# A change to a kernel

A Trainium2 kernel in raw Bass. Each change is traced through the code before it is run; then its result is given, and at the end why.

## The inputs

From the reference program:

~~~python
D_MODEL = 1024
BATCH = 1
SEQ = 256
DEPTH = 2
CHUNK = 64
N_MIXERS = 2
N_A_LAYERS = (DEPTH + 1) // 2
N_B_LAYERS = DEPTH // 2
EPS = 1e-6
RET_HEADS = 4
RET_QK_DIM = D_MODEL // RET_HEADS
RET_V_DIM = 2 * RET_QK_DIM
RET_V_WIDTH = RET_HEADS * RET_V_DIM
RET_IN_WIDTH = 2 * D_MODEL + 2 * RET_V_WIDTH
ROPE_BASE = 10000.0
SGU_BLOCK = 128
SGU_GROUPS = 8
SGU_FFN = 6 * D_MODEL
SGU_HALF = SGU_FFN // 2
SGU_GROUP_DIM = SGU_HALF // SGU_GROUPS
PEER_HEADS = 8
PEER_NKEYS = 128
PEER_EXPERTS = PEER_NKEYS * PEER_NKEYS
PEER_KEY_DIM = 256
PEER_HALF = PEER_KEY_DIM // 2
PEER_TOPK = 16
PEER_TOKEN_BLOCK = 128
DEPTH_2 = 1
MEM_LEN = 256
ATT_WIDTH = D_MODEL // 2
HEAD_DIM = 64
N_ATT_HEADS = ATT_WIDTH // HEAD_DIM
CONV_WIDTH = D_MODEL - ATT_WIDTH
CONV_K = 3
DILATED_PATTERNS = ((128, 1), (512, 4), (2048, 16))
N_MEM_HEADS = 4
MEM_HEAD_DIM = D_MODEL // N_MEM_HEADS
D_FF = 4 * D_MODEL
NORM_EPS = 1e-6
NEG_INF = -1e30
IN_COLS = 3 * ATT_WIDTH + 3 * CONV_WIDTH
def setup_inputs(seed=0):
    out = dict(first_inputs(seed))
    for name, value in second_inputs(seed + 1).items():
        if name != "x":
            out[name + "_2"] = value
    return out
def setup_inputs(seed=0):
    import zlib
    import numpy as np
    out = dict(_drawn_inputs(seed))
    spreads = {}
    factors = {'sgu_b_in': 4.619,
     'sgu_ln_g': 4.043,
     'sgu_ln_b': 7.774,
     'g_mix_2': 3.757,
     'g_attn_out_2': 8.0,
     'g_conv_out_2': 8.0,
     'g_xattn_2': 8.0,
     'g_mem_2': 8.0,
     'g_mlp_2': 4.993,
     'g_final_2': 2.736}
    for name, (base, spread) in spreads.items():
        noise = np.random.default_rng([zlib.crc32(name.encode()), seed]).standard_normal(out[name].shape)
        drawn = base * np.exp(spread * noise) if base else spread * noise
        out[name] = __import__('jax').numpy.asarray(drawn.astype(out[name].dtype))
    for name, factor in factors.items():
        out[name] = (out[name] * factor).astype(out[name].dtype)
    return out
~~~

## The kernel

This version passes the check below. Parts that the changes do not touch are left out, as marked.

~~~python
import collections
from contextlib import ExitStack
import numpy as np
import concourse.bass as bass
from concourse import mybir
F32 = mybir.dt.float32
F32R = mybir.dt.float32r
BF16 = mybir.dt.bfloat16
I32 = mybir.dt.int32
U32 = mybir.dt.uint32
ALU = mybir.AluOpType
ACT = mybir.ActivationFunctionType
AX_X = mybir.AxisListType.X
P = 128
D = 1024
S = 256
TT = S // P
KD = D // P
EPS = 1e-6
CHUNK = 64
RET_HEADS = 4
# ... lines 22 to 56 left out
def matrices(w):
    out = [(("ret_in",), w["ret_w_in"][0], 8, range(12)), (("ret_out",), w["ret_w_out"][0], 16, range(2)),
            (("query", 0), w["peer_w_query"][0], 8, range(4)),
            (("sgu_v",), w["sgu_w_in"][0], 8, range(6, 12)), (("sgu_u",), w["sgu_w_in"][0], 8, range(6)),
# ... lines 61 to 68 left out
    order = list(range(kt // BK))
    return order[::-1] if mat == ("w_out",) else order
def pick_slots():
    opened = [{0: (0, 1, 2, 3, 4, 6, 7), OPEN_AT: (5, 8, 9)}, {0: (0, 1, 2, 3, 4, 6, 7), OPEN_AT: (5,), OPEN_LOW_AT: (8, 9)}]
    at, before, held = [], [], {}
    for l in range(2):
        free, row, old = collections.deque(), [], []
        for s in range(TT * PICKS):
            free.extendleft(reversed(opened[l].get(s, ())))
            slot = free.popleft()
            free.append(slot)
            row.append(slot)
            old.append(held.get(slot))
            held[slot] = l * TT * PICKS + s
        at.append(row)
        before.append(old)
# ... lines 85 to 97 stand in the diff
            held[place[-1]] = v * KD + k
    return place, before
def numbered(names):
    return {name: i for i, name in enumerate(names)}
def sums_in_order():
    out = [("ret_in", c) for c in range(12)] + [("ret_y", h) for h in range(RET_HEADS)] + [("ret_out", c) for c in range(2)]
    out += [("query", 0, c) for c in range(4)] + [("peer", 0, t) for t in range(TT)]
    out += [("sgu_v", c) for c in range(6)] + [("sgu_u", c) for c in range(6)] + [("sgu_out", c) for c in range(2)]
# ... lines 106 to 112 left out
def small_in_order():
    def turned(n):
        return [("hT", n, t, g) for t in range(TT) for g in range(2)]
    def mods(*vs):
        return [("mod", v, half) for v in vs for half in range(2)]
    out = mods(0, 1) + turned(0) + mods(2, 3, 4, 5) + [("ret_s", h) for h in range(RET_HEADS)] + [("ygT", b) for b in range(8)] + mods(6, 7)
# ... lines 119 to 134 left out
def two_blocks(nc, w, out):
    MATS = matrices(w)
    blocks, first_block_of = [], {}
# ... lines 138 to 143 left out
    SMALL = small_in_order()
# ... lines 145 to 158 left out
    ADA_AT, ADA_BEFORE = ada_places()
    with ExitStack() as ctx:
        def sb(name, shape, dt=F32):
            return ctx.enter_context(nc.sbuf_tensor(name, shape, dt))
        def sem(name):
            return ctx.enter_context(nc.semaphore(name))
        mod_base = (nc.sbuf_base + 31) // 32 * 32
        mod = sb("mod", [P, 2, 3, D])
        ring_base = (nc.sbuf_base + 31) // 32 * 32
        ring = sb("ring", [P, R, BK, BN])
        arena_base = (nc.sbuf_base + 31) // 32 * 32
        ARENA = 24832
        arena = sb("arena", [P, ARENA])
# ... lines 172 to 174 left out
        x = sb("x", [P, TT, D])
        gain_base = (nc.sbuf_base + 31) // 32 * 32
        gain = sb("gain", [P, 2, D])
        ident = sb("ident", [P, P])
        ones = sb("ones", [P, P])
        junk = sb("junk", [P, D], BF16)
# ... lines 181 to 186 left out
        hs = hp[0]
        col = sb("col", [P, 113])
        def at(name, offset, *shape, dt=F32):
            assert offset + int(np.prod(shape)) <= ARENA, name
# ... lines 191 to 198 stand in the diff
        r_sT, r_decay = at("r_sT", 16384, RET_HEADS, 384), at("r_decay", 17920, RET_HEADS, 384)
        r_cos, r_sin, r_tmp = at("r_cos", 19456, S), at("r_sin", 19712, S), at("r_tmp", 22528, 2, 512)
        r_turn, r_int = at("r_turn", 23552, S), at("r_int", 23808, S, dt=I32)
        r_pos, r_ang = at("r_pos", 24064, S, dt=I32), at("r_ang", 24320, S)
        p_s, p_qT, p_keysT = at("p_s", 4096, TT, 2048), at("p_qT", 18432, 2, 4, S), at("p_keysT", 20480, 16, P)
        arena_rows = [at(f"uv{i}", 8192 + 2048 * i, 2, D) for i in range(6)]
        low_rows = [at(f"uv_low{i}", 2048 * i, 2, D) for i in range(2)]
        high_rows = [nc.alloc_sbuf_tensor_at(f"uv_high{i}", [P, 2, D], F32, offset=high_base + 8192 * (2 + i))[:] for i in range(2)]
        uv_rows = arena_rows + high_rows + low_rows
        p_h = nc.alloc_sbuf_tensor_at("p_h", [P, TT, D], F32, offset=gain_base)[:]
        p_tmp = at("p_tmp", 4096, D)
# ... lines 210 to 217 left out
        p_iota, p_diag = col[:, 97:113], at("p_diag", 24160, DIAGS, P)
        s_u, s_v, s_h = at("s_u", 4096, CU, S), at("s_v", 10240, TT, HALF), at("s_h", 10240, TT, D)
# ... lines 220 to 223 left out
        m_h = nc.alloc_sbuf_tensor_at("m_h", [P, TT, D], F32, offset=mod_base)[:]
        m_kT = nc.alloc_sbuf_tensor_at("m_kT", [P, KD, S], F32, offset=mod_base + 8192)[:]
        m_v = nc.alloc_sbuf_tensor_at("m_v", [P, TT, D], F32, offset=mod_base)[:]
        m_row_gain = nc.alloc_sbuf_tensor_at("m_row_gain", [P, D], F32, offset=mod_base + 8192)[:]
        b_h = at("b_h", 4096, TT, D)
# ... lines 229 to 231 left out
        b_mT = (at("b_m_high", 12296, KD, S, dt=F32R), at("b_m_low", 14344, KD, S, dt=F32R))
# ... lines 233 to 235 left out
        n_qT, n_p, n_pT = at("n_qT", 6144, KD, S), at("n_p", 8192, 2, TT, S), at("n_pT", 9216, 2, TT, S)
        n_oT = (at("n_o_high", 10240, KD, S, dt=F32R), at("n_o_low", 12288, KD, S, dt=F32R))
# ... lines 238 to 241 left out
        w_in = [sem(f"w_in{i}") for i in range(R)]
        w_high, w_low = sem("w_high"), sem("w_low")
        t_high = sem("t_high")
        w_used = sem("w_used")
        sum_ready = sem("sum_ready")
        sum_taken = [sem(f"sum_taken{i}") for i in range(3)]
        small_ready = sem("small_ready")
        small_taken = [sem(f"small_taken{i}") for i in range(2)]
        x_in, c_in, cst_in, bias_in = sem("x_in"), sem("c_in"), sem("cst_in"), sem("bias_in")
        rope_in, decay_in = sem("rope_in"), sem("decay_in")
        gain_in = [sem("gain_in0"), sem("gain_in1")]
# ... lines 253 to 260 stand in the diff
        rope_ang, rope_raw, rope_ready = sem("rope_ang"), sem("rope_raw"), sem("rope_ready")
        scores_ready = sem("scores_ready")
        y_sq, y_ms, y_root, yg_ready = sem("y_sq"), sem("y_ms"), sem("y_root"), sem("yg_ready")
        keys_in = sem("keys_in")
        best_ready, exp_ready, idx_ready = sem("best_ready"), sem("exp_ready"), sem("idx_ready")
        uv_in = [sem(f"uv_in{i}") for i in range(ROW_SLOTS)]
        dot_ready, diag_ready, uv_used = sem("dot_ready"), sem("diag_ready"), sem("uv_used")
        choice_step = sem("choice_step")
        sgu_in, ws_in, ws_zero = sem("sgu_in"), sem("ws_in"), sem("ws_zero")
        v_raw, v_gelu, v_ms, v_root, v_ready = (sem(n) for n in ("v_raw", "v_gelu", "v_ms", "v_root", "v_ready"))
        us_ready, us_done = sem("us_ready"), sem("us_done")
        mem_in, hyb_in = sem("mem_in"), sem("hyb_in")
        sq_ready, cms_ready, croot_ready, mcv_ready = sem("sq_ready"), sem("cms_ready"), sem("croot_ready"), sem("mcv_ready")
        smax_ready, e_ready, p_ready = sem("smax_ready"), sem("e_ready"), sem("p_ready")
        arow_ready = sem("arow_ready")
        relu_ready, a_ready, a_low = sem("relu_ready"), sem("a_ready"), sem("a_low")
        out_ready, out_done = sem("out_ready"), sem("out_done")
        dve_step, act_step, pool_step = sem("dve_step"), sem("act_step"), sem("pool_step")
        conv_in_ready = sem("conv_in_ready")
        def own(eng, step):
            count, pending = [0], {}
            def did(ins, signal=step, value=None):
                if signal is step:
                    count[0] += 1
                    value = count[0]
                ins.then_inc(signal, 1)
                pending[signal.name] = (signal, value)
            def settle():
                for signal, value in pending.values():
                    eng.wait_ge(signal, value)
                pending.clear()
            return did, settle
        def wait_block_free(eng, old):
            if old in ends_sum:
                which, value = ends_sum[old]
                eng.wait_ge(kv_ready if which == "kv" else sum_ready, value)
            else:
                eng.wait_ge(w_used, old + 1 - sum(e <= old for e in ends_sum))
# ... lines 299 to 303 left out
        def taken_small(name):
            i = SMALL[name]
# ... lines 306 to 308 left out
        def small_of(name):
            return small[SMALL[name] % 2]
        kv_pair = (SUM[("peer", 1, 1)] + 1) % 3
        landed = {}
        loads = [0] * ROW_SLOTS
        for l in range(2):
# ... lines 315 to 330 stand in the diff
            return mod[:, part // 3, part % 3, :]
        def wait_mod(eng, v):
            for half in range(2):
                eng.wait_ge(*taken_small(("mod", v, half)))
        block = ctx.enter_context(nc.Block())
        bc = lambda ap, shape: ap.broadcast_to(shape)
# ... lines 337 to 347 stand in the diff
                    wait_block_free(sp, i - R)
                sp.dma_start(ring[:, i % R], blocks[i]).then_inc(w_in[i % R], 16)
            sp.wait_ge(out_ready, 1)
            sp.dma_start(out[0].rearrange("(t p) d -> p t d", p=P), b_h[:, :, :]).then_inc(out_done, 16)
            sp.wait_ge(out_done, 16)
        @block.gpsimd
        def _(pool):
            def load_gain(n, row):
                if n >= 2:
                    pool.wait_ge(gain_used, n - 1)
                pool.dma_start(gain[:, n % 2, :], bc(row, [P, D])).then_inc(gain_in[n % 2], 16)
            def gathers(l):
                for s in range(TT * PICKS):
                    if s % TOPK == 0:
                        pool.wait_ge(idx_ready, l * UNITS + s // TOPK + 1)
                    if s == OPEN_AT:
                        pool.wait_ge(small_ready, SMALL[("scores", l, 3, TT - 1)] + 1)
# ... lines 365 to 368 left out
                    if SLOT_BEFORE[l][s] is not None:
# ... lines 370 to 374 left out
            def convolution():
# ... lines 376 to 378 left out
                for q in range(4):
                    did(G.tensor_scalar(b_cv[:, q, :], b_uT[:, q, 0:S], col[:, 84 + q:85 + q], None, ALU.mult))
                settle()
                for tap in (1, 2):
                    for q in range(4):
                        did(G.tensor_scalar(b_sq[:, q, :], b_uT[:, q, tap:tap + S],
                                            col[:, 84 + 4 * tap + q:85 + 4 * tap + q], None, ALU.mult))
                    settle()
                    did(G.tensor_tensor(b_cv, b_cv, b_sq, ALU.add))
# ... lines 388 to 393 left out
            gain_rows = {v: w["norm_mix" if part == 1 else "norm_ffn"][l:l + 1] for v, (l, part) in enumerate(MODS) if part in (1, 4)}
            def load_gain_and_bias(v):
                l, part = MODS[v]
                if v in gain_rows:
                    n = sorted(gain_rows).index(v)
# ... lines 399 to 415 stand in the diff
            pool.dma_start(s_vbias, bc(w["sgu_b_in"][0:1, HALF:2 * HALF], [P, HALF])).then_inc(sgu_in, 16)
            pool.dma_start(s_bs.rearrange("p g i -> p (g i)"), bc(w["sgu_b_s"].rearrange("a g i -> a (g i)"), [P, GROUPS * P])).then_inc(sgu_in, 16)
            modulation_rows(range(8, 12))
            pool.wait_ge(x_ready, NORM[3] + 1)
            pool.dma_start(m_h, w["mem_2"][0].rearrange("(t p) d -> p t d", p=P)).then_inc(mem_in, 16)
            pool.dma_start(m_row_gain, bc(w["g_mem_2"].rearrange("(a d) -> a d", a=1), [P, D])).then_inc(mem_gain_in, 16)
            gathers(1)
            pool.wait_ge(dot_ready, 2 * TT * PICKS)
            rows = (w["norm_final"], w["g_mix_2"], w["g_xattn_2"], w["g_mlp_2"], w["g_final_2"])
            for n, row in enumerate(rows):
# ... lines 426 to 428 left out
                if n == 1:
                    pool.wait_ge(x_ready, NORM[4] + 1)
                    pool.dma_start(b_mask, w["att_mask"]).then_inc(hyb_in, 16)
                    pool.dma_start(b_many, w["att_many"]).then_inc(hyb_in, 16)
                    pool.dma_start(b_ga, bc(w["g_attn_out_2"].rearrange("(a d) -> a d", a=1), [P, 512])).then_inc(hyb_in, 16)
        @block.tensor
        def _(pe):
# ... lines 436 to 439 left out
            def open_small(name):
                i = SMALL[name]
# ... lines 442 to 448 left out
            def rows_product(name, mat, n, lhs, kt, before=None):
# ... lines 450 to 452 left out
                for step, kb in enumerate(order):
                    if before:
                        before(kb)
                    high, low = split(first_block_of[mat + (n,)] + step)
# ... lines 457 to 465 left out
            def columns_product(name, mat, n, rhs, kt=KD, before=None, parts=None):
                parts = range(kt // BK) if parts is None else parts
# ... lines 468 to 470 left out
                for kb in parts:
                    if before:
                        before(kb)
                    i = first_block_of[mat + (n,)] + kb
                    high, low = split(i)
                    for nt in range(4):
                        for k in range(BK):
                            kk = kb * BK + k
                            n_tile = slice(nt * P, (nt + 1) * P)
                            for j, (a, b) in enumerate(((high, rhs[0]), (high, rhs[1]), (low, rhs[0]))):
                                mm = nc.tensor.matmul(acc[:, nt // 2, nt % 2 * S:(nt % 2 + 1) * S], a[:, k, n_tile], b[:, kk, :],
                                                      start=(kk == 0 and nt % 2 == 0 and j == 0), stop=(kk == kt - 1 and j == 2),
# ... lines 483 to 490 stand in the diff
                    nc.tensor.matmul(small_of(name)[:, :], ones[:], rows[:, half * 512:(half + 1) * 512],
                                     start=True, stop=True).then_inc(small_ready, 1)
            def turn_rows(n, h):
                for t in range(TT):
                    pe.wait_ge(h_ready, TT * NORM[n] + t + 1)
                    for g in range(2):
# ... lines 497 to 501 left out
                        mm.then_inc(small_ready, 1)
# ... lines 503 to 511 left out
            def retention():
                for c in range(4):
                    columns_product(("ret_in", c), ("ret_in",), c, hT, before=parts_of_hT(0))
# ... lines 515 to 519 left out
                for h in range(RET_HEADS):
# ... lines 521 to 531 left out
                    mm.then_inc(small_ready, 1)
                for h in range(RET_HEADS):
                    name = ("ret_y", h)
                    pe.wait_ge(scores_ready, h + 1)
# ... lines 536 to 543 left out
                def turn_head(h):
                    pe.wait_ge(yg_ready, h + 1)
                    for b in (2 * h, 2 * h + 1):
# ... lines 547 to 551 left out
                        mm.then_inc(small_ready, 1)
# ... lines 553 to 560 left out
            def peer(l):
                n = 1 + 2 * l
                turn_rows(n, p_h)
                def scores(c):
                    pe.wait_ge(keys_in, 16 * (l + 1))
                    pe.wait_ge(*taken_sum(("query", l, c)))
                    for t in range(TT):
# ... lines 568 to 572 left out
                        mm.then_inc(small_ready, 1)
# ... lines 574 to 577 left out
                def between(s):
                    if s in (2, 10, 18, 26):
                        part = (2, 10, 18, 26).index(s)
# ... lines 581 to 589 left out
                for i in range(UNITS):
                    t, h = divmod(i, PEER_HEADS)
                    if l == 0 and i == WS_UNIT:
                        pe.wait_ge(ws_zero, 1)
                        for b in range(2):
                            name = ("ws_sum", b)
                            open_small(name)
                            nc.tensor.matmul(small_of(name)[:, :], ones[:], s_wsT[:, 4 * b:4 * b + 4, :].rearrange("p g i -> p (g i)"),
                                             start=True, stop=True).then_inc(small_ready, 1)
# ... lines 599 to 612 left out
                    if h == PEER_HEADS - 1:
                        pe.wait_ge(uv_used, (l * TT + t + 1) * PICKS)
                        pe.sem_inc(sum_ready, 1)
# ... lines 616 to 640 left out
            def sgu():
# ... lines 642 to 652 left out
                def mix(b):
# ... lines 654 to 661 left out
                    mm.then_inc(small_ready, 1)
# ... lines 663 to 673 left out
            def softmax_turned(tag, h, blocks_of):
# ... lines 675 to 678 left out
                mm.then_inc(small_ready, 1)
            def hybrid():
# ... lines 681 to 694 left out
                def att_out(h):
# ... lines 696 to 702 left out
                    nc.tensor.matmul(o[:, HD:2 * HD], pT[:, 2 * P:3 * P], vh[:, 1, :], start=False, stop=True)\
                        .then_inc(small_ready, 1)
# ... lines 705 to 715 left out
                for h in range(HEADS):
# ... lines 717 to 723 left out
                    if h == CONV_AT:
# ... lines 725 to 728 left out
                        mm.then_inc(small_ready, 1)
                def halves(kb):
# ... lines 731 to 733 left out
                    for t in range(TT):
# ... lines 735 to 739 left out
                        mm.then_inc(small_ready, 1)
# ... lines 741 to 744 left out
            def memory():
# ... lines 746 to 758 left out
                def attend(h):
# ... lines 760 to 767 left out
                    mm.then_inc(small_ready, 1)
# ... lines 769 to 812 left out
        def _(dve):
# ... lines 814 to 829 left out
            def lows_hT(n):
                for t in range(TT):
                    for g in range(2):
                        name = ("hT", n, t, g)
                        part = (slice(None), slice(4 * g, 4 * g + 4), slice(t * P, (t + 1) * P))
                        low_of(hT_low[part], hT_high[part], small_of(name)[:, :].rearrange("p (k t) -> p k t", t=P), name)
# ... lines 836 to 849 stand in the diff
                for n, count in enumerate(counts):
                    lows(first + n)
                    adas(count)
            scaled = [0]
            def scale_row(v):
                scaled[0] += 1
                dve.wait_ge(mod_gain_in, 16 * scaled[0])
                for half in range(2):
                    name, part = ("mod", v, half), slice(half * 512, (half + 1) * 512)
                    dve.wait_ge(small_ready, SMALL[name] + 1)
                    did(V.scalar_tensor_tensor(out=mod_of(v)[:, part], in0=small_of(name)[:, :], scalar=1.0, in1=mod_gain[:, part],
                                               op0=ALU.add, op1=ALU.mult), *taken_small(name))
                settle()
                dve.sem_inc(mod_gain_used, 1)
            def norm(n, src, dst, scale, shift=None, gain_row=None, tmp=None, shift_mod=None, begun=False):
                i = NORM[n]
                tmp = dst if tmp is None else tmp
# ... lines 867 to 870 left out
                if not begun:
                    dve.sem_inc(x_ready, 1)
                if gain_row is not None:
# ... lines 874 to 878 left out
                if gain_row is not None:
                    dve.sem_inc(gain_used, 1)
# ... lines 881 to 883 left out
                if shift_mod is not None:
                    wait_mod(dve, shift_mod)
                for t in range(TT):
# ... lines 887 to 889 left out
                    elif shift is None:
                        ins = V.tensor_scalar(dst[:, t, :], tmp[:, t, :], rstd[:, t:t + 1], None, ALU.mult)
                    else:
                        ins = V.scalar_tensor_tensor(out=dst[:, t, :], in0=tmp[:, t, :], scalar=rstd[:, t:t + 1], in1=shift,
                                                     op0=ALU.mult, op1=ALU.add)
                    did(ins, h_ready, TT * i + t + 1)
            def add_product(name, c, tmp, gate=None):
# ... lines 897 to 899 left out
                if gate is None:
                    did(V.tensor_tensor(xc, xc, acc[:, :, :], ALU.add), *taken_sum(name))
                else:
                    did(V.tensor_tensor(tmp, acc[:, :, :], bc(gate[:, c * 512:(c + 1) * 512].unsqueeze(1), [P, TT, 512]), ALU.mult),
                        *taken_sum(name))
                    settle()
                    did(V.tensor_tensor(xc, xc, tmp, ALU.add))
# ... lines 907 to 916 stand in the diff
                lows_hT(0)
                lows(1)
            def rotary_tables():
# ... lines 920 to 923 left out
                did(V.tensor_scalar(r_ang, r_ang, col[:, 96:97], None, ALU.mult))
# ... lines 925 to 929 left out
                for part in (TWO_PI_1, TWO_PI_2, TWO_PI_3):
                    did(V.scalar_tensor_tensor(out=r_ang, in0=r_turn, scalar=-part, in1=r_ang, op0=ALU.mult, op1=ALU.add))
# ... lines 932 to 936 left out
                did(V.tensor_scalar(r_cos, r_turn, -2.0, 1.0, ALU.mult, ALU.add))
                settle()
            def rotate(c):
# ... lines 940 to 945 left out
                cs, sn = bc(r_cos.unsqueeze(1), both), bc(r_sin.unsqueeze(1), both)
# ... lines 947 to 954 left out
                did(V.tensor_tensor(d[:, :, 0, :], d[:, :, 0, :], ta, ALU.subtract))
                did(V.tensor_tensor(d[:, :, 1, :], d[:, :, 1, :], tb, ALU.add), rope_ready, c + 1)
                settle()
            def retention():
# ... lines 959 to 965 stand in the diff
                        rotate(c)
                dve.wait_ge(decay_in, 16)
                for h in range(RET_HEADS):
                    name = ("ret_s", h)
                    dve.wait_ge(small_ready, SMALL[name] + 1)
                    did(V.tensor_tensor(r_sT[:, h, :], small_of(name)[:, 0:384], r_decay[:, h, :], ALU.mult),
# ... lines 972 to 977 stand in the diff
                        low_of(r_ygT[1][:, 2 * b:2 * b + 2, :].rearrange("p f t -> p (f t)"),
                               r_ygT[0][:, 2 * b:2 * b + 2, :].rearrange("p f t -> p (f t)"), small_of(name)[:, :], name)
                for h in range(RET_HEADS):
                    dve.wait_ge(y_sq, 2 * (h + 1))
                    did(V.tensor_scalar(hs[:, 2:4], hs[:, 0:2], 1.0 / 512, EPS, ALU.mult, ALU.add), y_ms, h + 1)
# ... lines 983 to 989 left out
                        ins = V.scalar_tensor_tensor(out=g, in0=sum_of(name)[:, t, :], scalar=hs[:, 6 + t:7 + t], in1=g,
                                                     op0=ALU.mult, op1=ALU.mult)
                        did(ins, *(taken_sum(name) if t else (dve_step, None)))
                    settle()
# ... lines 994 to 1002 stand in the diff
                    add_product(("ret_out", c), c, r_tmp[:, :, :], mod[:, 0, 2, :])
                    if c == 0:
                        scale_row(MOD[0, 4])
            def choose(l, i, step):
                t, h = divmod(i, PEER_HEADS)
# ... lines 1008 to 1010 left out
                rows = [p_s[:, t, h * 256 + p * P:h * 256 + (p + 1) * P] for p in range(2)]
                eqs = [p_eq[:, p, :].rearrange("p (a b) -> p a b", b=TOPK) for p in range(2)]
                chose_before()
                if step == 0:
                    dve.wait_ge(*taken_small(("scores", l, h // 2, t)))
                    for p in range(2):
                        chose(V.max(p_top[:, p, 0:8], rows[p]))
                elif step == 1:
                    for p in range(2):
                        chose(V.max_index(p_pos[:, p, 0:8], p_top[:, p, 0:8], rows[p]))
                elif step == 2:
                    for p in range(2):
                        chose(V.match_replace(p_row[:, p, :], p_top[:, p, 0:8], rows[p], LOWEST))
                elif step == 3:
                    for p in range(2):
                        chose(V.max(p_top[:, p, 8:16], p_row[:, p, :]))
                elif step == 4:
# ... lines 1028 to 1070 left out
            def peer(l):
# ... lines 1072 to 1074 left out
                first = query_first[l]
# ... lines 1076 to 1083 left out
                for i in range(UNITS):
# ... lines 1085 to 1087 left out
                    for k in range(TOPK):
# ... lines 1089 to 1098 left out
                        if s in (3, 9, 17):
                            lows(first + 5 + (3, 9, 17).index(s))
                        if s == 40:
                            if l == 1:
                                lows_hT(6)
                            lows(first + 9)
# ... lines 1105 to 1110 left out
            def add_experts(l, t):
                name = ("peer", l, t)
                dve.wait_ge(sum_ready, SUM[name] + 1)
                did(V.tensor_tensor(p_tmp.rearrange("p (a b) -> p a b", b=512), sum_of(name)[:, :, :],
                                    mod[:, 1, 2, :].rearrange("p (a b) -> p a b", b=512), ALU.mult), *taken_sum(name))
                settle()
                did(V.tensor_tensor(x[:, t, :], x[:, t, :], p_tmp, ALU.add))
                settle()
            def us_low(b):
                high = s_us[0][:, 2 * b:2 * b + 2, :].rearrange("p f (t i) -> p t f i", i=P)
                us = s_t[:, 4 + 2 * (b % 2):6 + 2 * (b % 2), :].rearrange("p f (t i) -> p t f i", i=P)
                low_of(s_us[1][:, :, 2 * b:2 * b + 2, :], high, us, signal=(us_done, b + 1))
# ... lines 1123 to 1133 stand in the diff
                        *taken_sum(name))
                    settle()
                    dve.sem_inc(v_raw, 1)
                lows_and_adas(first_block_of[("sgu_u", 0)] + 2, (1, 2))
                dve.wait_ge(v_gelu, 6)
# ... lines 1139 to 1145 stand in the diff
                    did(V.tensor_scalar(s_v[:, t, :], s_v[:, t, :], hs[:, 2 + t:3 + t], None, ALU.add))
                settle()
                lows_and_adas(first_block_of[("sgu_u", 2)] + 2, (1, 1))
                for t in range(TT):
                    did(V.tensor_tensor_reduce(out=s_t.rearrange("p a b -> p (a b)"), in0=s_v[:, t, :], in1=s_v[:, t, :],
                                               scale=1.0, scalar=0.0, op0=ALU.mult, op1=ALU.add, accum_out=hs[:, 4 + t:5 + t]))
                    settle()
                lows_and_adas(first_block_of[("sgu_u", 3)] + 2, (1, 1))
                scale_row(MOD[1, 4])
                did(V.tensor_scalar(ms[:], hs[:, 4:6], 1.0 / HALF, EPS, ALU.mult, ALU.add), v_ms, 1)
                lows_and_adas(first_block_of[("sgu_u", 4)] + 2, (1, 1))
# ... lines 1157 to 1161 left out
                lows_and_adas(first_block_of[("sgu_u", 5)] + 2, (1, 1))
                for b in range(CU // 2):
                    name = ("mixed", b)
                    for q in range(2):
                        f = 2 * b + q
                        g = f // (CU // GROUPS)
                        did(V.scalar_tensor_tensor(out=s_t[:, q, 0:P], in0=s_wsum[:, g, :], scalar=col[:, 56 + f:57 + f],
                                                   in1=s_bs[:, g, :], op0=ALU.mult, op1=ALU.add))
                    settle()
                    dve.wait_ge(small_ready, SMALL[name] + 1)
# ... lines 1172 to 1179 left out
                    if b % 2 == 0:
                        dve.wait_ge(*taken_sum(("sgu_u", b // 2)))
# ... lines 1182 to 1192 left out
            def hybrid():
# ... lines 1194 to 1217 left out
                def att_step(h):
# ... lines 1219 to 1221 left out
                    dve.wait_ge(small_ready, SMALL[name] + 1)
# ... lines 1223 to 1244 left out
                dve.sem_inc(conv_in_ready, 1)
# ... lines 1246 to 1249 left out
                dve.wait_ge(small_ready, SMALL[name] + 1)
                did(V.tensor_scalar(b_rs, small_of(name)[:, 0:S], 1.0 / 512, EPS, ALU.mult, ALU.add), *taken_small(name))
                settle()
                dve.sem_inc(cms_ready, 1)
# ... lines 1254 to 1260 left out
                dve.sem_inc(mcv_ready, 1)
                low_of(b_mT[1][:, 4:8, :], b_mT[0][:, 4:8, :], b_cvn)
                settle()
                dve.sem_inc(mcv_ready, 1)
# ... lines 1265 to 1272 left out
                dve.sem_inc(cms_ready, 1)
# ... lines 1274 to 1286 left out
            def memory():
# ... lines 1288 to 1296 left out
                def head_probs(h):
                    name, hm = ("matt", h), hp[h % 2]
                    dve.wait_ge(e_ready, 2 * (HEADS + h + 1))
                    dve.sem_inc(taken_sum(name)[0], 1)
# ... lines 1301 to 1324 left out
            def mlp():
                norm(8, x, b_h, gain[:, 1, :], gain_row=3)
                lows_hT(8)
                for c in range(8):
# ... lines 1329 to 1333 left out
                    dve.sem_inc(a_low, 1)
                for c in range(2):
                    lows(block_after(("down",), c))
                    add_product(("down", c), c, None)
# ... lines 1338 to 1344 stand in the diff
            sgu()
            peer(1)
            hybrid()
            memory()
            mlp()
            settle()
            dve.sem_inc(out_ready, 1)
        @block.scalar
        def _(act):
# ... lines 1354 to 1356 left out
            def highs(upto):
                while split_blocks[0] <= upto:
                    i = split_blocks[0]
                    if high_before[i] is not None:
# ... lines 1361 to 1368 left out
            def norm_root(n, src):
                did(A.activation(eps[:, 1:2], eps[:, 0:1], ACT.Sqrt))
                act.wait_ge(x_ready, NORM[n] + 1)
# ... lines 1372 to 1375 left out
            def take_hT(n):
                for t in range(TT):
                    for g in range(2):
                        name = ("hT", n, t, g)
                        act.wait_ge(small_ready, SMALL[name] + 1)
                        high_of(hT_high[:, 4 * g:4 * g + 4, t * P:(t + 1) * P],
                                small_of(name)[:, :].rearrange("p (k t) -> p k t", t=P))
            def take_small(name, dst, src):
                act.wait_ge(small_ready, SMALL[name] + 1)
# ... lines 1385 to 1394 left out
            def retention():
# ... lines 1396 to 1414 left out
                def yg_high(h):
                    for b in (2 * h, 2 * h + 1):
                        act.wait_ge(small_ready, SMALL[("ygT", b)] + 1)
# ... lines 1418 to 1439 left out
            def peer(l):
# ... lines 1441 to 1452 left out
                first = query_first[l]
# ... lines 1454 to 1533 left out
            def hybrid():
                norm_root(4, x)
                act.wait_ge(x_ready, NORM[5] + 1)
# ... lines 1537 to 1565 left out
                for t in range(TT):
                    act.wait_ge(small_ready, SMALL[("att_rows", t)] + 1)
# ... lines 1568 to 1570 left out
            def memory():
# ... lines 1572 to 1582 left out
                def turned_and_out(h):
                    for g in (h, h + 1):
                        take_small(("mattT", g), n_pT[:, g % 2, :, :].rearrange("p m t -> p (m t)"), small_of(("mattT", g))[:, :])
                    for g in (h, h + 1):
                        act.wait_ge(small_ready, SMALL[("matto", g)] + 1)
# ... lines 1588 to 1600 left out
            def mlp():
                norm_root(8, x)
                take_hT(8)
                for c in range(8):
# ... lines 1605 to 1611 left out
                    act.sem_inc(relu_ready, 1)
# ... lines 1613 to 1617 left out
            act.dma_start(r_pos, bc(w["positions"], [P, S])).then_inc(rope_in, 16)
# ... lines 1619 to 1683 left out
~~~

## The check

Each version is built for the chip and then run in the instruction-level simulator with its race detector on. The run must end, and the outputs must be finite and agree with the reference within bounds. A version can fail by a data race, a semaphore race, a deadlock, NaN or inf, wrong values, a read of memory that it has not written, or a refusal by the build. The simulator fills memory that was never written with NaN and refuses most reads of bytes that still belong to an earlier tile.

## Change 1, to the kernel above

~~~diff
--- before.py
+++ after.py
@@ -85,13 +85,13 @@
     return at, before
 MODS = [(0, 1), (0, 0), (1, 0), (1, 1), (0, 2), (0, 3), (0, 4), (0, 5), (1, 2), (1, 3), (1, 4), (1, 5)]
 MOD = {name: v for v, name in enumerate(MODS)}
-STAGED = ([[("arena", 8192 + 1024 * i) for i in range(8)], [("arena", 16384 + 1024 * i) for i in range(6)] + [("arena", 2048), ("arena", 3072)]]
-          + 5 * [[("arena", 20480), ("arena", 21504), ("mod", 4), ("mod", 5)]] + [[("arena", 20480), ("arena", 21504), ("mod", 5)]]
-          + 4 * [[("arena", 22528), ("arena", 23552), ("mod", 5)]])
+STAGED = (6 * [[("arena", 20480), ("arena", 21504), ("mod", 4), ("mod", 5)]])[2:] + 2 * [[("arena", 20480), ("arena", 21504), ("arena", 17920), ("arena", 18944)]] \
+    + 2 * [[("arena", 22528), ("arena", 23552), ("mod", 4), ("mod", 5)]] + [[("arena", 22528), ("arena", 23552), ("mod", 5)], [("arena", 22528), ("arena", 23552)]]
+SUMMED = 4 * [3] + [4, 5] + [3, 3, 4, 5]
 def ada_places():
     place, before, held = [], [], {}
     for v, allowed in enumerate(STAGED):
-        free = [a for a in sorted(allowed, key=lambda a: held.get(a, -1))]
+        free = sorted(allowed, key=lambda a: held.get(a, -1))
         for k in range(KD):
             place.append(free[k % len(free)])
             before.append(held.get(place[-1]))
@@ -191,8 +191,10 @@
             return nc.alloc_sbuf_tensor_at(name, [P, *shape], dt, offset=arena_base + 4 * offset)[:]
         hT_high, hT_low = at("hT_high", 0, KD, S, dt=F32R), at("hT_low", 2048, KD, S, dt=F32R)
         hT = (hT_high, hT_low)
+        first_rows = [at(f"first{k}", (8192 + 2048 * k) if k < 7 else 2048, 2, D) for k in range(KD)]
         ada_rows = {a: mod[:, a[1] // 3, a[1] % 3, :] if a[0] == "mod" else at(f"ada{a[1]}", a[1], D) for a in sorted(set(ADA_AT))}
         mod_gain, bias_row = gain[:, 0, :], gain[:, 1, :]
+        first_bias = at("first_bias", 0, 2, D)
         r_qT, r_kT = at("r_qT", 4096, KD, S), at("r_kT", 6144, KD, S)
         r_ygT = (at("r_yg_high", 4096, 16, S, dt=F32R), at("r_yg_low", 8192, 16, S, dt=F32R))
         r_v, r_h, r_g = at("r_v", 8192, TT, 2048), at("r_h", 4096, TT, D), at("r_g", 12288, TT, 2048)
@@ -253,8 +255,9 @@
         gain_used = sem("gain_used")
         c_ready, ones_ready = sem("c_ready"), sem("ones_ready")
         x_ready, root_ready, h_ready = sem("x_ready"), sem("root_ready"), sem("h_ready")
-        first_in = {a: sem(f"first_in_{a[1]}") for a in sorted(set(ADA_AT[:2 * KD]))}
-        ada_in = {a: sem(f"ada_in_{a[0]}{a[1]}") for a in sorted(set(ADA_AT[2 * KD:]))}
+        first_in = [sem(f"first_in{k}") for k in range(KD)]
+        first_bias_in, first_used = sem("first_bias_in"), sem("first_used")
+        ada_in = {a: sem(f"ada_in_{a[0]}{a[1]}") for a in ada_rows}
         ada_used, bias_zero = sem("ada_used"), sem("bias_zero")
         mod_gain_in, mod_gain_used = sem("mod_gain_in"), sem("mod_gain_used")
         kv_ready, kv_taken, mem_gain_in = sem("kv_ready"), sem("kv_taken"), sem("mem_gain_in")
@@ -315,16 +318,18 @@
             for s in range(TT * PICKS):
                 loads[SLOT[l][s]] += 1
                 landed[l, s] = (uv_in[SLOT[l][s]], 16 * loads[SLOT[l][s]])
-        ada_landed, ada_loads = [(first_in[a], 16) for a in ADA_AT[:2 * KD]], {a: 0 for a in ada_in}
-        for a in ADA_AT[2 * KD:]:
+        ada_landed, ada_loads = [], {a: 0 for a in ada_in}
+        for a in ADA_AT:
             ada_loads[a] += 1
             ada_landed.append((ada_in[a], 16 * ada_loads[a]))
+        def summed(v):
+            return mod[:, SUMMED[v - 2] // 3, SUMMED[v - 2] % 3, :]
         def load_ada(eng, j):
-            (l, part), k, old = MODS[j // KD], j % KD, ADA_BEFORE[j]
-            if old is not None and old % KD == KD - 1:
-                eng.wait_ge(small_ready, SMALL[("mod", old // KD, 1)] + 1)
-            elif old is not None:
-                eng.wait_ge(ada_used, old + 2)
+            (l, part), k, old = MODS[2 + j // KD], j % KD, ADA_BEFORE[j]
+            if old is not None:
+                eng.wait_ge(ada_used, old + (1 if old % KD == KD - 1 else 2))
+            if ADA_AT[j] == ("arena", 17920) and old is None:
+                eng.wait_ge(scores_ready, RET_HEADS)
             eng.dma_start(ada_rows[ADA_AT[j]], w["ada_w"][l, k * P:(k + 1) * P, part * D:(part + 1) * D]).then_inc(ada_landed[j][0], 16)
         def mod_of(v):
             l, part = MODS[v]
@@ -337,11 +342,10 @@
         @block.sync
         def _(sp):
             sp.dma_start(col[:], w["cols"]).then_inc(c_in, 16)
-            for j in range(KD):
-                load_ada(sp, j)
-            sp.dma_start(x[:], w["x"][0].rearrange("(t p) d -> p t d", p=P)).then_inc(x_in, 16)
-            for j in range(KD, 2 * KD):
-                load_ada(sp, j)
+            for k in range(KD):
+                if k == 6:
+                    sp.dma_start(x[:], w["x"][0].rearrange("(t p) d -> p t d", p=P)).then_inc(x_in, 16)
+                sp.dma_start(first_rows[k].rearrange("p a d -> p (a d)"), w["ada_w"][0, k * P:(k + 1) * P, 0:2 * D]).then_inc(first_in[k], 16)
             sp.dma_start(ident[:], w["ident"]).then_inc(cst_in, 16)
             for i in range(limit):
                 if i >= R:
@@ -399,17 +403,19 @@
                     if n:
                         pool.wait_ge(mod_gain_used, n)
                     pool.dma_start(mod_gain, bc(gain_rows[v], [P, D])).then_inc(mod_gain_in, 16)
-                if v:
-                    pool.wait_ge(ada_used, KD * (v - 1) + 1)
-                pool.wait_ge(bias_zero, 1 + (v >= 8))
+                if v > 2:
+                    pool.wait_ge(ada_used, KD * (v - 3) + 1)
+                if v == 8:
+                    pool.wait_ge(bias_zero, 3)
                 pool.dma_start(bias_row[0:1, :], w["ada_b"][l:l + 1, part * D:(part + 1) * D]).then_inc(bias_in, 16)
             def modulation_rows(vs):
                 for v in vs:
                     load_gain_and_bias(v)
-                    for j in range(v * KD, (v + 1) * KD):
+                    for j in range((v - 2) * KD, (v - 1) * KD):
                         load_ada(pool, j)
-            load_gain_and_bias(0)
-            load_gain_and_bias(1)
+            pool.wait_ge(bias_zero, 2)
+            pool.dma_start(first_bias[0:1].rearrange("p a d -> p (a d)"), w["ada_b"][0:1, 0:2 * D]).then_inc(first_bias_in, 16)
+            pool.dma_start(mod_gain, bc(gain_rows[0], [P, D])).then_inc(mod_gain_in, 16)
             modulation_rows(range(2, 8))
             gathers(0)
             pool.wait_ge(x_ready, NORM[2] + 1)
@@ -483,8 +489,12 @@
                                                       skip_group_check=True)
                     mm.then_inc(sum_ready if kb == kt // BK - 1 else w_used, 1)
             def sum_mod(v):
-                pe.wait_ge(ada_used, (v + 1) * KD)
-                rows = ada_rows[ADA_AT[(v + 1) * KD - 1]]
+                if v < 2:
+                    pe.wait_ge(first_used, KD)
+                    rows = first_rows[KD - 1][:, 1 - v, :]
+                else:
+                    pe.wait_ge(ada_used, (v - 1) * KD)
+                    rows = summed(v)
                 for half in range(2):
                     name = ("mod", v, half)
                     open_small(name)
@@ -836,14 +846,16 @@
             ada_done = [0]
             def adas(count):
                 for j in range(ada_done[0], ada_done[0] + count):
-                    v, k = divmod(j, KD)
+                    v, k = 2 + j // KD, j % KD
                     rows = ada_rows[ADA_AT[j]]
                     dve.wait_ge(*ada_landed[j])
                     if k == 0:
-                        dve.wait_ge(bias_in, 16 * (v + 1))
+                        dve.wait_ge(bias_in, 16 * (v - 1))
                     if j:
                         dve.wait_ge(ada_used, j)
-                    did(V.scalar_tensor_tensor(out=rows, in0=rows, scalar=col[:, k:k + 1], in1=ada_rows[ADA_AT[j - 1]] if k else bias_row,
+                    if k == KD - 1 and v > 2:
+                        dve.wait_ge(small_ready, SMALL[("mod", v - 1, 1)] + 1)
+                    did(V.scalar_tensor_tensor(out=summed(v) if k == KD - 1 else rows, in0=rows, scalar=col[:, k:k + 1], in1=ada_rows[ADA_AT[j - 1]] if k else bias_row,
                                                op0=ALU.mult, op1=ALU.add), ada_used, j + 1)
                 ada_done[0] += count
             def lows_and_adas(first, counts):
@@ -907,10 +919,17 @@
                 settle()
             def first_modulations():
                 dve.wait_ge(c_ready, 1)
-                adas(KD)
-                dve.wait_ge(x_in, 16)
-                dve.sem_inc(x_ready, 1)
-                adas(KD)
+                dve.wait_ge(first_bias_in, 16)
+                for k in range(KD):
+                    rows, before = [first_rows[i].rearrange("p a d -> p (a d)") if i >= 0 else first_bias.rearrange("p a d -> p (a d)") for i in (k, k - 1)]
+                    dve.wait_ge(first_in[k], 16)
+                    if k:
+                        dve.wait_ge(first_used, k)
+                    did(V.scalar_tensor_tensor(out=rows, in0=rows, scalar=col[:, k:k + 1], in1=before, op0=ALU.mult, op1=ALU.add),
+                        first_used, k + 1)
+                    if k == 6:
+                        dve.wait_ge(x_in, 16)
+                        dve.sem_inc(x_ready, 1)
                 scale_row(0)
                 norm(0, x, r_h, mod[:, 0, 1, :], mod[:, 0, 0, :], shift_mod=1, begun=True)
                 lows(0)
@@ -959,7 +978,7 @@
                 for c in range(12):
                     if c == 8:
                         scale_row(3)
-                    lows_and_adas(2 * c + 2, (0, 0) if c == 0 else (1, 1) if c < 4 else (2, 2))
+                    lows_and_adas(2 * c + 2, (0, 0) if c == 0 else (1, 1) if c < 4 else (1, 2) if c < 10 else (2, 2))
                     if c == 0:
                         rotary_tables()
                     if c < 4:
@@ -972,6 +991,7 @@
                         *taken_small(name))
                     settle()
                     dve.sem_inc(scores_ready, 1)
+                adas(4)
                 def yg_low(h):
                     for b in (2 * h, 2 * h + 1):
                         name = ("ygT", b)
@@ -994,9 +1014,10 @@
                     dve.sem_inc(yg_ready, 1)
                     if h:
                         yg_low(h - 1)
+                    adas(1)
                 yg_low(RET_HEADS - 1)
                 first = first_block_of[("ret_out", 0)]
-                lows_and_adas(first + 1, (2, 2, 2, 2, 2))
+                lows_and_adas(first + 2, (2, 2, 2, 2))
                 wait_mod(dve, MOD[0, 2])
                 for c in range(2):
                     lows(block_after(("ret_out",), c))
@@ -1123,11 +1144,11 @@
             def sgu():
                 norm(2, x, s_h, mod[:, 0, 1, :], mod[:, 0, 0, :], shift_mod=MOD[1, 0])
                 lows_hT(2)
-                did(V.memset(bias_row, 0.0), bias_zero, 2)
+                did(V.memset(bias_row, 0.0), bias_zero, 3)
                 dve.wait_ge(sgu_in, 16 * 2)
                 for c in range(6):
                     name = ("sgu_v", c)
-                    lows_and_adas(first_block_of[("sgu_v", 6 + c)] + 2, (1, 2) if c else (2, 2))
+                    lows_and_adas(first_block_of[("sgu_v", 6 + c)] + 2, (1, 2))
                     dve.wait_ge(sum_ready, SUM[name] + 1)
                     vc = s_v[:, :, c * BN:(c + 1) * BN]
                     did(V.tensor_tensor(vc, sum_of(name)[:, :, :], bc(s_vbias[:, c * BN:(c + 1) * BN].unsqueeze(1), [P, TT, BN]), ALU.add),
@@ -1139,7 +1160,7 @@
                 for t in range(TT):
                     did(V.tensor_reduce(hs[:, t:t + 1], s_v[:, t, :], AX_X, ALU.add))
                 settle()
-                lows_and_adas(first_block_of[("sgu_u", 1)] + 2, (1, 1))
+                lows_and_adas(first_block_of[("sgu_u", 1)] + 2, (1, 2))
                 did(V.tensor_scalar(hs[:, 2:4], hs[:, 0:2], -1.0 / HALF, None, ALU.mult))
                 settle()
                 for t in range(TT):
@@ -1338,7 +1359,8 @@
                 norm(9, x, b_h, gain[:, 0, :], gain_row=4)
             did(V.memset(ones[:], 1.0), ones_ready, 1)
             did(V.memset(eps[:], EPS), ones_ready, 2)
-            did(V.memset(bias_row, 0.0), bias_zero, 1)
+            did(V.memset(first_bias, 0.0), bias_zero, 1)
+            did(V.memset(bias_row, 0.0), bias_zero, 2)
             first_modulations()
             retention()
             peer(0)
~~~

### Trace

1. Hunks in order.
- `STAGED` now has 10 lists (v=2..11), j=0..79; `SUMMED` is new.
- New names: `first_rows` (arena 8192+2048k, the last at 2048) and `first_bias` (arena 0..2048).
- New semaphores: `first_in[k]`, `first_bias_in`, `first_used`.
- `load_ada`: new `ada_used` values, a `scores_ready` wait; the `small_ready` wait is removed.
- SP loads eight 2D-wide rows.
- Pool: `bias_zero` and `ada_used` waits altered, `first_bias` load added.
- `sum_mod` reads `first_rows[7]` or `summed(v)`.
- `adas`: the last row writes `summed(v)` behind a `small_ready` wait.
- `first_modulations` is rewritten; `adas` counts change in `retention` and `sgu`; memsets are renumbered.

2. Places. A=20480, B=21504, M4 and M5 in `mod`, C=17920, E=18944.
- v=2..5 (j=0..31): A,B,M4,M5,A,B,M4,M5.
- v=6: C and E are unheld and sort first, so j=32..39 is C,E,A,B,C,E,A,B. v=7 (j=40..47) repeats it.
- v=8, 9 (j=48..63): 22528, 23552, M4, M5, twice each.
- v=10: held 60, 61, 63, so j=64..71 is 22528, 23552, M5, 22528, 23552, M5, 22528, 23552.
- v=11: held 70, 71, so the two places alternate from 22528.
- `summed`: v=2..5 slot 3, v=6 slot 4, v=7 slot 5, v=8 slot 3, v=9 slot 3, v=10 slot 4, v=11 slot 5.

3. Counts of `adas`. Retention: c=1..3 give 6, c=4..9 give 18, c=10, 11 give 8, so 32 at the loop's end. Then 4+4+8=16, total 48, matching v=2..7. The old count was 6+32+10=48 beyond the first 16. `sgu`: 18+3+3+2+2+2+2=32, total 80. Both totals agree.

4. First rows. `first_bias` is zeroed (`bias_zero` 1), and pool waits `bias_zero>=2` before writing its partition 0 and before the first `bias_row` load. DVE waits `first_bias_in` 16, `first_in[k]` and `first_used>=k`. `MODS[0]=(0,1)` takes half `1-v`=1, columns D..2D, which is part 1. Rows 0..6 span 8192..22528, so `first_rows[6]` covers A and B.

5. Does pool's load j=0 into A collide with `first_rows[6]`? `load_ada(pool, 0)` has `old=None` and the place is not 17920, so it waits on nothing. Ahead of it stands `load_gain_and_bias(2)`. `gain_rows` holds parts 1 and 4: v=0, 3, 6, 8, 10. Correction: v=8 is (1,2), so the set is v=0 (0,1), 3 (1,1), 6 (0,4), 10 (1,4). v=2 is (1,0) and is absent, so no `mod_gain_used` wait runs. `if v > 2` is false, so no `ada_used` wait runs either.

6. The old code at this point waited `ada_used >= KD*(v-1)+1` = 9 for v=2. Also 20480 and 21504 were in old `STAGED[1]` (16384+1024i, i=4, 5), so `old` was set and `load_ada` waited `ada_used >= old+2`. Both waits are gone, and no `first_used` wait replaces them on pool. The pool lines from `pool.wait_ge(bias_zero, 2)` to `modulation_rows(range(2, 8))` are all printed.

7. Following it through. `bias_zero` reaches 2 after the fourth DVE memset, before `first_modulations`. Pool then issues `first_bias`, `mod_gain`, `bias_row`, and j=0 into arena 20480..21504, j=1 into 21504..22528. SP writes the same bytes with `first_rows[6]` (8192+12288=20480, length 2048), waiting on nothing. DVE reads and writes them at k=6 and reads them again at k=7. The Trainium skill, "DMA: Bandwidth & Descriptors", states that only a completion semaphore orders two DMAs. No semaphore joins the SP load, the pool loads and the DVE step. Pool lines 388 to 393 are left out; they fall before `gain_rows`, and no hunk touches them, so they cannot name the new `first_used`. This is an unordered write against write, and against the DVE access, on every schedule. Part 2... of the values: j=0 carries `ada_w[1]` rows, so either `first_rows[6]` or row j=0 is also corrupted.

8. Removed `small_ready` wait. The last row is now only read by DVE step `old`, whose completion is `ada_used = old+1`. Other rows are read by step `old+1`, complete at `old+2`. Both values match. PE now reads `summed(v)` instead of the staged row.

9. `summed` slot 3 against PE. Step j=15 (v=3) writes slot 3 after `small_ready >= SMALL[("mod",2,1)]+1`, which covers PE's read for v=2. Slot 3 is `mod[:,1,0,:]`; it is `mod_of` for (1,0), which is v=2. Is the modulation overwritten? `mod_of` returns `mod[:, part // 3, part % 3, :]`, by part only, so (1,0) lands in slot 0 and slot 3 belongs to part 3 (v=5, v=9). For v=5 the result replaces its own sum after PE read it. The sum for v=2 going to slot 3 is harmless. How (1,0) in slot 0 relates to `norm(0)` is unchanged by the diff.

10. v=8 writes slot 3 in `sgu`, after `peer(0)` used it on DVE, and v=9 waits for PE's read of v=8. M4 and M5 are staged in `sgu` after waits on `ada_used` 32 and `x_ready`; j=51 needs `ada_used>=32` and follows pool's `x_ready` wait. v=10 sums into slot 4 after j=62's row was read at step 63.

11. C and E over `r_decay` (17920..19456) and `r_cos` (19456 on). j=32 waits `scores_ready>=4`, which follows the four reads of `r_decay` and all `rotate` calls; j=33 is issued behind it. E spans 18944..19968, covering `r_cos` and `r_sin`, both last read before the scores. `r_sT` ends at 16384+1536=17920. This closes on `eng.wait_ge(scores_ready, RET_HEADS)`.

12. Deadlock at v=6? Pool waits `mod_gain_used>=2` (given at c=8) and `ada_used>=25`, both met inside the c loop. `adas(4)` follows the scores loop, so j=32's wait is already satisfied. Step j=31 needs PE's `sum_mod(4)`; the PE call sites are left out.

13. Bias waits. `bias_in >= 16*(v-1)`: v=2 is the first load, 16. The load for v waits `ada_used >= 8(v-3)+1`, the completion of step k=0 of v-1, so loads on `bias_in` do not overlap. v=8 waits `bias_zero>=3`, matching the `sgu` memset.

14. Weighing. The operands are fp32 SBUF tensors starting at partition 0, inside `ARENA`, so the build should accept them. The first fault is in steps 5 to 7: pool's loads j=0 and j=1 write arena 20480..22528 with nothing ordering them against SP's load of `first_rows[6]` or the DVE step on it. It comes in the first microseconds on every schedule. A refused read of `first_rows[6]` holding `ada20480` bytes, or wrong values, would come later, since the two DMA writes clash first. The forecast is a data race.

Verdict before the run: it fails with a data race (chance of passing: 4 in 100).

### Result

The version failed with a data race.

~~~text
RaceCondition: Single-core race (core 0)
WRITE(ada20480_62) without proper synchronization with prior op WRITE(first6_58) that updates first_in6 to 16, but this WRITE only waited on first_in6 >= 0. Both are SDMA packets (numbered per (queue, engine) ring, over the whole run, in the order their producers registered them): prior is packets on HWDGE queue of SP (qSPDynamicHW) engines 0,1,2,3,4,5,6,7,8,9,10,11,12,13,14,15 (#8 on engine 0); current is packets on SWDGE queue 0 (qPoolDynamic) engines 0,1,2,3,4,5,6,7,8,9,10,11,12,13,14,15 (#3 on engine 0): different DMA queues, and nothing but a waited semaphore orders packets across queues. [cut]
Prior Instruction I-171 :  SP DMACopy out=[dt.float32@first6_58_set:[[2048, 128], [1, 2048]]] in=[dt.float32@in_ada_w_set+4718592:[[6144, 128], [1, 2048]]] queue=qSPDynamicHW mode=Copy oob_is_err=True cce_op=AluOpType.bypass single_packet=False ant_dge_precooked=True  update:S[first_in6]+=16
Current Instruction I-475 :  PL DMACopy out=[dt.float32@ada20480_62_set:[[1024, 128], [1, 1024]]] in=[dt.float32@in_ada_w_set+6291456:[[6144, 128], [1, 1024]]] queue=qPoolDynamic mode=Copy oob_is_err=True cce_op=AluOpType.bypass single_packet=False ant_dge_precooked=False  update:S[ada_in_arena20480]+=16
~~~

## Trying a fix

Steps 5 to 7 found it. The message's `first6` is `first_rows[6]`, loaded by SP (I-171, engines' packet #8); `ada20480` is pool's load j=0 (I-475, #3), which counted `first_in6 >= 0`. Pool needs `first_used` at `KD`, since DVE step k=7 still reads row 6; this covers j=1 too.

~~~diff
--- before.py
+++ after.py
@@ -417,4 +417,5 @@
             pool.dma_start(first_bias[0:1].rearrange("p a d -> p (a d)"), w["ada_b"][0:1, 0:2 * D]).then_inc(first_bias_in, 16)
             pool.dma_start(mod_gain, bc(gain_rows[0], [P, D])).then_inc(mod_gain_in, 16)
+            pool.wait_ge(first_used, KD)
             modulation_rows(range(2, 8))
             gathers(0)
~~~

`first_used` reaches 8 only after every SP row has landed and the last DVE read of `first_rows[6]` is done, so loads j=0 and j=1 are ordered. No cycle arises: the steps need `first_bias`, issued earlier by pool, and SP's loads. The remaining risk is a hidden fault: left-out waits on `ada_used`, whose counts shifted by 16, or PE's order of `sum_mod` calls against the new `small_ready` wait. Recounted places and totals agree, so passing is likely. Chance of passing: 84 in 100.

The patched version passed the check.

The patch cures the fault: pool's loads j=0 and j=1 now wait until DVE's last read of row 6, and the run, not made on a chip, passed whole. It also confirms that the simulator met no deadlock or further fault behind the race. The wait also holds back the v=2 `bias_row` load and j=2 and j=3 into `mod`, which do not touch `first_rows`, so their overlap with the first steps is given up.

## Why change 1 failed

The deciding rule is in the Trainium skill, "DMA: Bandwidth & Descriptors": DMAs on different queues are ordered only through semaphores that are waited on. Before the change, 20480 was held by j=12, so its next load waited for `ada_used >= 14`. The new `first_rows` are outside `held`, so `ADA_BEFORE[0]` is None.

A chip could be harmed too (not run): if pool's load lands before step k=7 has read the row, either the contents of `first_rows[6]` or pool's row is overwritten.

The trace in hindsight. Steps 5 to 7 decided it, with the real cause; the message names the predicted pair of DMA writes.

Two statements were false, each corrected in its own step:
- Step 5, "v=0, 3, 6, 8, 10": the set is 0, 3, 6, 10.
- Step 9, slot 3 "is `mod_of` for (1,0)": (1,0) maps to slot 0, and slot 3 is part 3 (v=5, 9).

A third, in step 7, was too strong: "either `first_rows[6]` or row j=0 is also corrupted" depends on timing and was not run. Where pool's load lands after step k=7 has read row 6, neither is harmed. Steps 7 and 12 rested on left-out pool lines and PE call sites. The race shows that the pool lines hold no protecting wait, and the patched version shows no deadlock at j=31. No second fault was named, and none showed.

To carry over. When buffers are taken out of a table that derives reuse waits from the previous holder, compute their address ranges and check what the first table-managed load into the same bytes now waits on.
